# A change to a kernel

A Trainium2 kernel in Tile for eight cores. Each change is traced through the code before it is run; then its result is given, and at the end why.

## The inputs

From the reference program:

~~~python
D_MODEL = 1024
BATCH = 1
SEQ = 2048
DEPTH = 1
EPS = 1e-6
GRID_W = 64
D_MIX = D_MODEL
GLA_HEADS = 4
GLA_DK = 64
GLA_DV = 128
GLA_KEY_WIDTH = GLA_HEADS * GLA_DK
GLA_WIDTH = GLA_HEADS * GLA_DV
GLA_GATE_RANK = 16
GLA_GATE_NORM = 16.0
GLA_CHUNK = 64
ATT_HEADS = 8
ATT_KV_HEADS = 2
ATT_HEAD_DIM = 64
ATT_WIDTH = ATT_HEADS * ATT_HEAD_DIM
ATT_KV_WIDTH = ATT_KV_HEADS * ATT_HEAD_DIM
Q_BLOCK = 128
ROPE_THETA = 10000.0
N_GROUPS = 8
EXPERTS_PER_GROUP = 8
N_EXPERTS = N_GROUPS * EXPERTS_PER_GROUP
TOP_K = 2
D_EXPERT = 512
MOE_BLOCK = 128
IN_SIZES = (GLA_KEY_WIDTH, GLA_KEY_WIDTH, GLA_WIDTH, GLA_WIDTH,
            GLA_GATE_RANK, GLA_GATE_RANK,
            ATT_WIDTH, ATT_KV_WIDTH, ATT_KV_WIDTH)
D_IN = 2336
kernel_name = "hymba_gla_axialgqa_hmoe_encoder"
_drawn_inputs = setup_float32
def setup_float32(seed: int = 0) -> dict:
    key = jax.random.key(0)
    ks = jax.random.split(key, 24)
    f32 = jnp.float32
    L = DEPTH
    def nrm(k, shape, scale):
        return jax.random.normal(k, shape, f32) * scale
    def gain(k, shape):
        return 1.0 + 0.02 * jax.random.normal(k, shape, f32)
    return {
        "x": nrm(ks[0], (BATCH, SEQ, D_MODEL), 1.0),
        "norm1_gain": gain(ks[1], (L, D_MODEL)),
        "w_in": nrm(ks[2], (L, D_MODEL, D_IN), D_MODEL ** -0.5),
        "gla_up_fwd": nrm(ks[3], (L, GLA_GATE_RANK, GLA_KEY_WIDTH), GLA_GATE_RANK ** -0.5),
        "gla_up_fwd_bias": nrm(ks[4], (L, GLA_KEY_WIDTH), 0.1),
        "gla_up_bwd": nrm(ks[5], (L, GLA_GATE_RANK, GLA_KEY_WIDTH), GLA_GATE_RANK ** -0.5),
        "gla_up_bwd_bias": nrm(ks[6], (L, GLA_KEY_WIDTH), 0.1),
        "gla_out_gain": gain(ks[7], (L, GLA_DV)),
        "q_norm_gain": gain(ks[8], (L, ATT_HEAD_DIM)),
        "k_norm_gain": gain(ks[9], (L, ATT_HEAD_DIM)),
        "att_out_gain": gain(ks[10], (L, ATT_WIDTH)),
        "w_out": nrm(ks[11], (L, D_MIX, D_MODEL), D_MIX ** -0.5),
        "norm2_gain": gain(ks[12], (L, D_MODEL)),
        "w_group": nrm(ks[13], (L, D_MODEL, N_GROUPS), D_MODEL ** -0.5),
        "b_group": nrm(ks[14], (L, N_GROUPS), 0.01),
        "w_expert": nrm(ks[15], (L, D_MODEL, N_EXPERTS), D_MODEL ** -0.5),
        "b_expert": nrm(ks[16], (L, N_EXPERTS), 0.01),
        "w_gate": nrm(ks[17], (L, N_EXPERTS, D_MODEL, D_EXPERT), D_MODEL ** -0.5),
        "w_up": nrm(ks[18], (L, N_EXPERTS, D_MODEL, D_EXPERT), D_MODEL ** -0.5),
        "w_down": nrm(ks[19], (L, N_EXPERTS, D_EXPERT, D_MODEL), D_EXPERT ** -0.5),
        "final_gain": gain(ks[20], (D_MODEL,)),
    }
def setup_float32(seed=0):
    import zlib
    import numpy as np
    out = dict(_drawn_inputs(seed))
    spreads = {}
    factors = {'gla_up_fwd_bias': 3.561,
     'gla_up_bwd_bias': 3.391,
     'gla_out_gain': 4.837,
     'q_norm_gain': 3.353,
     'k_norm_gain': 3.331,
     'att_out_gain': 3.208,
     'norm2_gain': 3.112,
     'b_group': 5.544,
     'b_expert': 5.631,
     'final_gain': 2.943}
    for name, (base, spread) in spreads.items():
        noise = np.random.default_rng([zlib.crc32(name.encode()), seed]).standard_normal(out[name].shape)
        drawn = base * np.exp(spread * noise) if base else spread * noise
        out[name] = __import__('jax').numpy.asarray(drawn.astype(out[name].dtype))
    for name, factor in factors.items():
        out[name] = (out[name] * factor).astype(out[name].dtype)
    return out
def setup_inputs():
    return {k: jnp.asarray(v).astype(jnp.bfloat16) for k, v in setup_float32(0).items()}
~~~

## The kernel

This version passes the check below. Parts that the changes do not touch are left out, as marked.

~~~python
import numpy as np
import concourse.bass as bass
import concourse.tile as tile
from concourse import mybir
from concourse.libnrt import PhysicalAddress, get_dma_mask_from_physical, logical_to_physical_core_id
from contextlib import ExitStack
F32 = mybir.dt.float32
F16 = mybir.dt.float16
BF = mybir.dt.bfloat16
I32 = mybir.dt.int32
U32 = mybir.dt.uint32
AF = mybir.ActivationFunctionType
ALU = mybir.AluOpType
AX = mybir.AxisListType
G8 = [list(range(8))]
# ... lines 16 to 22 left out
def _tables():
    T = 2048
# ... lines 25 to 35 left out
    ct = np.zeros((8, 128, 80), np.float32)
# ... lines 37 to 50 left out
    ct = ct.reshape(8 * 128, 80)
# ... lines 52 to 69 left out
def front(tc, ins, es, pp, tap):
    nc = tc.nc
    V, S, Gp, PE = nc.vector, nc.scalar, nc.gpsimd, nc.tensor
    R = {}
# ... lines 74 to 84 left out
    S.dma_start(out=g1b[:], in_=ins["norm1_gain"][0:1, :].broadcast_to([128, 1024]))
    cst = base.tile([128, 1184], F32, name="cst")
    S.dma_start(out=cst[:], in_=cst_d[:, :])
    R["cst"] = cst
    idf = cst[:, 0:128]
    idb = base.tile([128, 128], BF, name="idb")
# ... lines 91 to 100 left out
        S.activation(out, ss, AF.Ln, bias=epst[:], scale=1.0 / n)
        S.activation(out, out, AF.Exp, scale=-0.5)
# ... lines 103 to 109 left out
    ct = base.tile([128, 80], F32, name="ct")
    S.dma_start(out=ct[:], in_=ct_d[bass.ds(pid * 128, 128), :])
    R["ct"] = ct
    rtb = base.tile([128, 2, 2, 64], F32, name="rtb")
    S.dma_start(out=rtb[:].rearrange("p a b c -> p (a b c)"), in_=rt_d[bass.ds(pid * 128, 128), :])
    qg = base.tile([128, 64], BF, name="qg")
    kg = base.tile([128, 64], BF, name="kg")
    S.dma_start(out=qg[:], in_=ins["q_norm_gain"][0:1, :].broadcast_to([128, 64]))
    S.dma_start(out=kg[:], in_=ins["k_norm_gain"][0:1, :].broadcast_to([128, 64]))
# ... lines 119 to 198 left out
    with tc.collective(replica_groups=G8, shared_outs=[KV[:]], sems=1) as cc:
        cc.remote_dma_broadcast_einops(KV[:], send[:], remote_sem=cc.sems[0], repeat="R p f -> S p R f")
        cc.wait_inc(cc.sems[0], 16, acquire=[KV[:]])
    QA = pB.tile([128, 8, 256], F16, name="QA")
    QB = pB.tile([128, 8, 256], F16, name="QB")
    for t in range(2):
# ... lines 205 to 213 left out
        tp = pp.tile([128, 8, 128], F16, name="tpq", tag="T", bufs=2)
# ... lines 215 to 217 left out
        tp = pp.tile([128, 8, 128], F16, name="tpq", tag="T", bufs=2)
        for h in range(8):
            PE.transpose(tp[:, h], qhh[:, h].rearrange("p a d -> p (a d)"), idh[:])
        S.copy(QB[:, :, ts_], tp[:])
    QD = KD = zs = upf = bif = gt = blast = qs = ks = qd = kl = E1 = dec = Vg = klN = klNv = KVc = gsend = Am = G2 = s16 = fl = ogb = None
# ... lines 223 to 243 left out
        S.dma_start(out=upb[0:16, :, 0:64], in_=ins["gla_up_fwd"][0].rearrange("r (h d) -> r h d", h=4))
        S.dma_start(out=upb[16:32, :, 64:128], in_=ins["gla_up_bwd"][0].rearrange("r (h d) -> r h d", h=4))
        V.tensor_copy(upf[:], upb[:])
        bi = pG.tile([128, 4], BF, name="bi")
        S.dma_start(out=bi[0:64, :], in_=ins["gla_up_fwd_bias"][0].rearrange("(h d) -> d h", h=4))
        S.dma_start(out=bi[64:128, :], in_=ins["gla_up_bwd_bias"][0].rearrange("(h d) -> d h", h=4))
        bif = pG.tile([128, 4], F32, name="bif")
        V.tensor_copy(bif[:], bi[:])
    def gla_b():
        nonlocal gt, blast, qs, ks, qd, kl, E1, dec, s16, fl
# ... lines 254 to 274 left out
        fl = lambda a: a.rearrange("p h t -> p (h t)")
        rmf = rm[:].rearrange("p a b -> p (a b)")
        V.tensor_tensor_scan(fl(bb[0:64]), rmf[0:64], fl(la[0:64]), 0.0, ALU.mult, ALU.add)
        V.tensor_tensor_scan(fl(bb[64:128])[:, ::-1], rmf[64:128, ::-1], fl(la[64:128])[:, ::-1], 0.0, ALU.mult, ALU.add)
# ... lines 279 to 283 left out
        for lo, ir, il in ((0, 31, 63), (64, 32, 0)):
            sl = slice(lo, lo + 64)
            V.tensor_tensor(d14[sl], b4[sl], b4[sl, :, ir:ir + 1].broadcast_to([64, 16, 64]), ALU.subtract)
            V.tensor_tensor(d34[sl], b4[sl, :, il:il + 1].broadcast_to([64, 16, 64]), b4[sl], ALU.subtract)
            V.tensor_copy(blast[sl], b4[sl, :, il])
# ... lines 289 to 298 left out
        Gp.tensor_tensor(qd[:], QD[:], E2[:], ALU.mult)
        dec = pB.tile([128, 4, 4], F32, name="dec")
        S.activation(dec[:].rearrange("p h n -> p (h n)"), blast[:], AF.Exp, scale=s16)
    def gla_c():
        nonlocal Vg
        Vg = pB.tile([128, 2, 512], F32, name="Vg")
        for t in range(2):
            ps = pp.tile([128, 512], F32, name="ps_gv", tag="G", bufs=1)
            proj_nat(ps[:], t, 512, 512)
            S.copy(Vg[:, t], ps[:])
# ... lines 309 to 319 left out
    def gla_d():
        nonlocal KVc, gsend
        KVc = pB.tile([128, 4, 4, 128], F32, name="KVc")
        for t in range(2):
            for c in range(2):
# ... lines 325 to 328 left out
                if c == 0:
                    S.copy(KVc[:, t * 2 + c], ps[:])
# ... lines 331 to 336 left out
        V.tensor_reduce(gsend[:, 512:516], bl4, AX.X, ALU.add)
        for eng, lo, order in ((V, 0, (0, 1, 2, 3)), (Gp, 64, (3, 2, 1, 0))):
            sl = slice(lo, lo + 64)
            prev = KVc[sl, order[0]]
            for n in order[1:]:
                eng.tensor_tensor(gs[sl], prev, bc(dec[sl, :, n], 2, 128), ALU.mult)
                eng.tensor_tensor(gs[sl], gs[sl], KVc[sl, n], ALU.add)
                prev = gs[sl]
    def gla_e():
        nonlocal Am
        Am = []
        mk = pB.tile([128, 2, 128], I32, name="mk")
        V.tensor_copy(mk[:], cst[:, 128:384].rearrange("p (a c) -> p a c", a=2))
        Ab = gt["g1"][:].rearrange("p h t -> p (h t)")[:, 0:512].rearrange("p (h c) -> p h c", h=4)
        Gp.memset(Ab, 0.0)
        for t in range(2):
            A2 = pB.tile([128, 4, 128], F32, name=f"A{t}")
            Gp.memset(A2[:], 0.0)
            ts_ = slice(t * 128, (t + 1) * 128)
# ... lines 356 to 363 left out
    def gla_f():
        nonlocal G2, ogb
        ogb = pB.tile([128, 128], BF, name="ogb")
        S.dma_start(out=ogb[:], in_=ins["gla_out_gain"][0:1, :].broadcast_to([128, 128]))
        G2 = pB.tile([128, 2, 512], F32, name="G2")
        for t in range(2):
# ... lines 370 to 378 left out
            Gp.tensor_tensor(G2[:, t].rearrange("p (h e) -> p h e", h=4), den[:].rearrange("p (h e) -> p h e", h=4),
                             bc(ogb[:], 1, 4), ALU.mult)
            yield
    pH = pX = GST = st = None
    def exchange():
        nonlocal pH, pX, GST, st
# ... lines 385 to 388 left out
        pX = tc.alloc_tile_pool(name="gstx", bufs=1, side="right")
        R["pools"], R["pH"] = (pT, pB), pH
        R["pp"] = pp
        GST = pX.tile([128, 8, 516], F32, name="GST")
        with tc.collective(replica_groups=G8, shared_outs=[GST[:]], sems=1) as cc:
            cc.remote_dma_broadcast_einops(GST[:], gsend[:], remote_sem=cc.sems[0], repeat="R p f -> S p R f")
            cc.wait_inc(cc.sems[0], 16, acquire=[GST[:]])
        st = [pH.tile([128, 4, 128], F32, name=f"st{n}") for n in range(4)]
    aob = pB.tile([128, 512], BF, name="aob")
    S.dma_start(out=aob[:], in_=ins["att_out_gain"][0:1, :].broadcast_to([128, 512]))
    R["xs"] = xs
    mT = [base.tile([128, 2, 8, 128], BF, name=f"mT{t}") for t in range(2)]
    att_rs = [base.tile([128, 1], F32, name=f"att_rs{t}") for t in range(2)]
    att_ss = [base.tile([128, 4], F32, name=f"att_ss{t}") for t in range(2)]
    R["mT"], R["att_rs"] = mT, att_rs
    def kA(v, half, q2, ab, rows=slice(0, 128)):
        j = half * 4 + q2 * 2
        return KV[rows, j:j + 2, v * 512 + ab * 256:v * 512 + ab * 256 + 256]
    nms, Oalls = {}, {}
    Sx, Px, Tx, Cx = {}, {}, {}, {}
    def st_S(u):
        t, hp, half, hh = u
        ts_ = slice(t * 128, (t + 1) * 128)
# ... lines 412 to 416 left out
        for q2 in range(2):
            rows = slice(q2 * 64, q2 * 64 + 64)
            PE.matmul(S_[:, q2 * 512:(q2 + 1) * 512], QB[rows, hp * 2 + hh, ts_], kA(v, half, q2, 1, rows),
# ... lines 420 to 424 left out
        V.tensor_reduce(nm[:, hh, half:half + 1], S_[:], AX.X, ALU.max, negate=True)
        Pt = Px[u] = pT.tile([128, 1024], F16, name="Pt", bufs=3)
        S.activation(Pt[:], S_[:], AF.Exp, bias=nm[:, hh, half:half + 1])
    def st_T(u, i):
        Pt = Px.pop(u)
        tp = pp.tile([128, 8, 128], F16, name="tpp", tag="T", bufs=2)
        for k in range(8):
            PE.transpose(tp[:, k], Pt[:, k * 128:(k + 1) * 128], idh[:])
        PT = Cx[u] = pT.tile([128, 8, 128], F16, name="PT", bufs=3)
        (S.copy if i % 4 == 3 else V.tensor_copy)(PT[:], tp[:])
    def st_P(u, i):
        t, hp, half, hh = u
        v = hp // 2
        PT = Cx.pop(u)
# ... lines 439 to 443 left out
        S.copy(Oalls[t, hp][:, hh, half], Ot[:])
    def att_pair(t, hp):
# ... lines 446 to 467 left out
        if hp == 3:
            tot = pT.tile([128, 1], F32, name="ao_tot")
            V.tensor_reduce(tot[:], att_ss[t][:], AX.X, ALU.add)
            rsq(att_rs[t][:], tot[:], 512)
    wops = {}
    def w_op_a(t, src, k0, nk):
        hl_ = wops[t, k0] = pT.tile([128, 2, nk * 128], BF, name=f"wop{nk}")
        S.copy(hl_[:, 0], src)
        V.tensor_tensor(hl_[:, 1], src, hl_[:, 0], ALU.subtract)
    def w_op_b(t, k0, nk):
        hl_ = wops.pop((t, k0))
        tp = pp.tile([128, 2, nk, 128], BF, name="tpw", tag="T", bufs=2)
        for hl in range(2):
            for k in range(nk):
                PE.transpose(tp[:, hl, k], hl_[:, hl, k * 128:(k + 1) * 128], idb[:])
        V.tensor_copy(mT[t][:, :, k0:k0 + nk], tp[:])
    def gla_states():
        Lj = GST[:, :, 512:516].rearrange("p j h -> p h j")
        Wl = pX.tile([128, 4, 8, 8], F32, name="Wl")
        Ws = pX.tile([128, 4, 8], F32, name="Ws")
        Bt = ct[:, 0:64]
        for h in range(4):
            Gp.tensor_tensor(Wl[:, h], Bt.rearrange("p (j i) -> p j i", j=8), bc(Lj[:, h], 1, 8), ALU.mult)
        V.tensor_reduce(Ws[:], Wl[:], AX.X, ALU.add)
        S.activation(Ws[:], Ws[:], AF.Exp, scale=s16)
        V.tensor_tensor(Ws[:], Ws[:], bc(ct[:, 64:72], 1, 4), ALU.mult)
        Sin = pX.tile([128, 4, 128], F32, name="Sin")
# ... lines 495 to 501 left out
        for eng, lo, order in ((Gp, 64, (3, 2, 1, 0)), (V, 0, (0, 1, 2, 3))):
            sl = slice(lo, lo + 64)
            S.copy(st[order[0]][sl], Sin[sl])
            for a, b in zip(order[:-1], order[1:]):
                src = (Sin if a == order[0] else st[a])[sl]
                eng.tensor_tensor(st[b][sl], src, bc(dec[sl, :, a], 2, 128), ALU.mult)
                eng.tensor_tensor(st[b][sl], st[b][sl], KVc[sl, a], ALU.add)
    def gla_out(t):
# ... lines 510 to 519 left out
        S.copy(og[:], psf)
        S.activation(sq[:], psf, AF.Square)
        ss = pT.tile([128, 4], F32, name="ogss")
        V.tensor_reduce(ss[:], sq[:].rearrange("p (h e) -> p h e", h=4), AX.X, ALU.add)
        rs = pT.tile([128, 4], F32, name="ogrs")
        rsq(rs[:], ss[:], 128)
        Gp.tensor_tensor(sq[:], og[:], G2[:, t], ALU.mult)
        Gp.tensor_tensor(G2[:, t].rearrange("p (h e) -> p h e", h=4), sq[:].rearrange("p (h e) -> p h e", h=4),
                         bc(rs[:], 2, 128), ALU.mult)
    def filler():
# ... lines 530 to 539 left out
        pX.release()
        R["pR1b"] = tc.alloc_tile_pool(name="ring1b", bufs=1, side="right")
        R["load"](None, 4)
# ... lines 543 to 563 left out
        R["cc"].remote_dma_broadcast_einops(R["infs"][0][:], R["info"][0][:], remote_sem=R["cc"].sems[1],
                                            repeat="R p f -> S p R f")
# ... lines 566 to 571 left out
    late = []
    with tc.manual_schedule(engines={mybir.EngineType.PE}):
        st_S(units[0])
        st_S(units[1])
        for i, u in enumerate(units):
# ... lines 577 to 581 left out
            while late and late[0][0] <= i:
                late.pop(0)[1]()
# ... lines 584 to 586 left out
            if half == 1 and hh == 1:
                att_pair(t, hp)
                late.append((i + 3, lambda t=t, hp=hp: w_op_b(t, 4 + hp, 1)))
        for _ in fill:
            pass
        for _, f in late:
            f()
    return R
def weight_ring(tc, ins, R):
    nc = tc.nc
    V, S, Gp = nc.vector, nc.scalar, nc.gpsimd
    base = R["base"]
    pR = R["pR"] = tc.alloc_tile_pool(name="ring", bufs=1, side="right")
    pL = R["pL"] = tc.alloc_tile_pool(name="tail", bufs=1, side="right")
    N1, N2 = R["ring"] = RING
# ... lines 602 to 609 left out
    R["h_all"] = nc.dram_tensor("h_all", [2, 1024, 1024], BF)
    R["info"] = [pL.tile([128, 8], F32, name=f"info{t}") for t in range(2)]
    for t in range(2):
        Gp.memset(R["info"][t][:], 0.0)
    R["infs"] = [base.tile([128, 8, 8], F32, name=f"infs{t}") for t in range(2)]
# ... lines 615 to 619 left out
    def load(late, upto, after=None):
        while R["wnext"] < upto:
            m = R["wnext"]
            slot = (m + 2) % (N1 + 2 + N2)
            if slot >= N1 and "pR1b" not in R or slot >= N1 + 2 and late is None:
                return
            pool, tag, n = (pR, "w1", N1) if slot < N1 else (R["pR1b"], "w1b", 2) if slot < N1 + 2 else (late, "w2", N2)
            e, kind = m // 3, m % 3
            src = ins[("w_gate", "w_up", "w_down")[kind]][0, bass.ds(pid * 8 + e, 1)]
# ... lines 629 to 632 left out
            if after is not None:
                Gp.tensor_copy(t[:, 0, 0:1], after)
            d = nc.sync.dma_start(out=t[:], in_=src.rearrange("o (k p) c -> p (o k) c", p=128))
            if after is not None:
# ... lines 637 to 643 left out
    def landing(late):
# ... lines 645 to 647 left out
        pool, tag, n = (pR, "w1", N1) if slot < N1 else (R["pR1b"], "w1b", 2) if slot < N1 + 2 else (late, "w2", N2)
        return pool.tile([128, 4, 1024], BF, name="land", tag=tag, bufs=n)
    R["landing"] = landing
    def weights(e, late):
        load(late, 3 * e + 3)
        return [R["wt"][3 * e + j] for j in range(3)]
    R["weights"], R["load"] = weights, load
    def start(after):
        for j in range(2):
            Gp.tensor_copy(wout[j][:, 0, 0:1], after)
# ... lines 658 to 664 left out
        Gp.tensor_copy(g2T[:], g2b[:])
        nc.sync.dma_start(out=fgb[:], in_=ins["final_gain"][:].unsqueeze(0).broadcast_to([128, 1024]))
        Gp.tensor_tensor(wrf[:], wr[:], bc(g2T[:], 2, 72), ALU.mult)
        Gp.tensor_copy(wr2[:, 0], wrf[:])
        Gp.tensor_tensor(wr2[:, 1], wrf[:], wr2[:, 0], ALU.subtract)
        load(None, N1 - 2)
    R["start"] = start
def tail_h(tc, R, pp, tap, t):
    nc = tc.nc
    V, S, Gp, PE = nc.vector, nc.scalar, nc.gpsimd, nc.tensor
    pL, mT, wout, xs = R["pL"], R["mT"][t], R["wout"], R["xs"]
    h = R["h"] = pL.tile([128, 1024], F32, name="h")
    for part in range(2):
        ps = pp.tile([128, 1024], F32, name="ps_h", tag="S", bufs=2)
        for i in range(8):
            k, hl = part * 4 + i // 2, i % 2
            for n in range(2):
                PE.matmul(ps[:, n * 512:(n + 1) * 512], mT[:, hl, k], wout[part][:, k % 4, n * 512:(n + 1) * 512],
# ... lines 683 to 691 left out
    for n in range(2):
        c = slice(n * 512, n * 512 + 512)
        V.scalar_tensor_tensor(h[:, c], ps[:, c], R["att_rs"][t][:], h[:, c], ALU.mult, ALU.add)
        S.copy(hb[:, 0, c], h[:, c])
    for n in range(2):
        c = slice(n * 512, n * 512 + 512)
        V.tensor_tensor(hb[:, 1, c], h[:, c], hb[:, 0, c], ALU.subtract)
    hd = R["h_all"][t]
    if t == 0:
        R["ccm"] = tc.collective(replica_groups=G8, shared_outs=[hd, R["infs"][0][:]], sems=2)
        cc = R["cc"] = R["ccm"].__enter__()
        cc.remote_dma_broadcast_einops(hd, hb[:, 0], remote_sem=cc.sems[0], repeat="R p f -> S (R p) f")
    yield
def tail_route(tc, R, pp, tap, t, hook=None):
    nc = tc.nc
    V, S, Gp, PE = nc.vector, nc.scalar, nc.gpsimd, nc.tensor
    pL, h, hb, idb, info, oh64, brow = R["pL"], R["h"], R["hb"], R["idb"], R["info"], R["oh64"], R["brow"]
    IOT = R["cst"][:, 640:1152]
# ... lines 710 to 716 left out
    for hl in range(2):
        tp = pp.tile([128, 8, 128], BF, name="tpm", tag="T", bufs=2)
        for k in range(8):
            PE.transpose(tp[:, k], hb[:, hl, k * 128:(k + 1) * 128], idb[:])
        (V.tensor_copy if hl == 0 else S.copy)(hT[:, hl], tp[:])
        yield
    pl = pp.tile([128, 72], F32, name="ps_lg", tag="G", bufs=1)
    for j, (a, b) in enumerate(((0, 0), (0, 1), (1, 0))):
# ... lines 725 to 738 left out
    V.tensor_scalar(oh[:], IOT[:, 0:8], inf(0), None, ALU.is_equal)
# ... lines 740 to 743 left out
    V.tensor_reduce(el[:], sel[:].rearrange("p (g e) -> p e g", g=8), AX.X, ALU.add)
# ... lines 745 to 757 left out
    for j in (1, 2):
        eid = sm("eid", 1)
        V.tensor_scalar(eid[:], inf(0), 8.0, inf(j), ALU.mult, ALU.add)
        if t == 0 and j == 1:
            V.tensor_scalar(oh64[:], IOT[:, 0:64], eid[:], None, ALU.is_equal)
        else:
            V.scalar_tensor_tensor(oh64[:], IOT[:, 0:64], eid[:], oh64[:], ALU.is_equal, ALU.add)
def stage2(tc, ins, outs, R, pp, tap, late):
    nc = tc.nc
    V, S, Gp, PE = nc.vector, nc.scalar, nc.gpsimd, nc.tensor
    cst, ct, idb, idh, rsq, fgb = R["cst"], R["ct"], R["idb"], R["idh"], R["rsq"], R["fgb"]
    info, oh64, h_all, g2T = R["info"], R["oh64"], R["h_all"], R["g2T"]
    U, ONE, IOT, TOK = cst[:, 384:512], cst[:, 512:640], cst[:, 640:1152], cst[:, 1152:1168]
    PB = dict(tag="S", bufs=2)
    PT_ = dict(tag="T", bufs=2)
    PO = dict(tag="O", bufs=1)
    p2 = tc.alloc_tile_pool(name="moe", bufs=1)
    pX = tc.alloc_tile_pool(name="xg", bufs=3)
    p3 = tc.alloc_tile_pool(name="rt", bufs=1)
    iota16 = p2.tile([128, 384], F16, name="iota16")
    V.tensor_copy(iota16[:], IOT[:, 0:384])
    UB = p2.tile([128, 2, 128], BF, name="UB")
    V.tensor_copy(UB[:].rearrange("p a b -> p (a b)"), cst[:, 384:640])
    UH, ONH = UB[:, 0], UB[:, 1]
    UM = p2.tile([128, 128], BF, name="UM")
    V.tensor_tensor(UM[:], U, ONE, ALU.subtract)
    infs = R["infs"]
    R["cc"].wait_inc(R["cc"].sems[0], 16, acquire=[h_all[0]])
    R["cc"].wait_inc(R["cc"].sems[1], 16, acquire=[infs[0][:]])
    R["ccm"].__exit__(None, None, None)
    vals = p3.tile([128, 16, 12], F16, name="vals")
    V.memset(vals[:, :, 10:12], 1.0)
    V.tensor_copy(vals[:, :, 0], cst[:, 1168:1184])
    V.tensor_copy(vals[:, :, 1], TOK)
    O1 = p3.tile([128, 16, 384], F16, name="O1")
# ... lines 793 to 796 left out
    def place(t):
        c = slice(t * 8, t * 8 + 8)
        V.tensor_scalar(mem[:, c], infs[t][:, :, 0], ct[:, 72:73], None, ALU.is_equal)
        V.tensor_tensor_scan(cum[:, 0:t * 8 + 8], ONH[:, 0:t * 8 + 8], mem[:, 0:t * 8 + 8], 0.0, ALU.mult, ALU.add)
        pq = pp.tile([128, 8], F32, name="ps_pos", **PO)
        PE.matmul(pq[:], UM[:], mem[:, c], start=True, stop=False)
        PE.matmul(pq[:], ONH, cum[:, c], start=False, stop=True)
        ia = infs[t]
# ... lines 805 to 807 left out
    def onehots(t):
        c = slice(t * 8, t * 8 + 8)
        ia = infs[t]
# ... lines 811 to 813 left out
        for i in range(t * 8, t * 8 + 8):
            V.tensor_scalar(O1[:, i], iota16[:], -1.0e4, gp[:, i:i + 1], ALU.add, ALU.is_equal)
# ... lines 816 to 818 left out
        for i in range(t * 8, t * 8 + 8):
            for s in range(3):
                PE.matmul(psl[0][:, s], O1[:, i, s * 128:(s + 1) * 128], vals[:, i], start=i == 0 and s == 0,
                          stop=i == 15 and s == 2, skip_group_check=True)
    def early():
        onehots(0)
    mset = tc.manual_schedule(engines={mybir.EngineType.PE, mybir.EngineType.DVE, mybir.EngineType.Pool})
    mset.__enter__()
    with tc.collective(replica_groups=G8, shared_outs=[h_all[1], infs[1][:]], sems=2) as cc:
        th = tail_h(tc, R, pp, tap, 1)
        next(th)
        place(0)
        for _ in th:
            pass
        R["load"](late, 6)
        for _ in tail_route(tc, R, pp, tap, 1, early):
            pass
        cc.remote_dma_broadcast_einops(infs[1][:], R["info"][1][:], remote_sem=cc.sems[1], repeat="R p f -> S p R f")
        cc.remote_dma_broadcast_einops(h_all[1], R["hb"][:, 0], remote_sem=cc.sems[0], repeat="R p f -> S (R p) f")
        table(0)
        cc.wait_inc(cc.sems[1], 16, acquire=[infs[1][:]])
        cc.wait_inc(cc.sems[0], 16, acquire=[h_all[1]])
    R["load"](late, 7, after=infs[1][:, 0, 0:1])
    place(1)
    onehots(1)
    table(1)
    psl = psl[0]
    sl = p2.tile([128, 3, 12], F32, name="sl")
    sv = p2.tile([128, 3, 4], F16, name="sv")
    S.copy(sv[:, :, 0:2], psl[:, :, 0:2])
    S.copy(sv[:, :, 2:4], psl[:, :, 8:10])
    I8 = bc(IOT[:, 1:9], 1, 3)
    Ma = p3.tile([128, 3, 8], F32, name="Ma")
    Mb = p3.tile([128, 3, 8], F32, name="Mb")
    Mm = p3.tile([128, 3, 8], BF, name="Mm")
    V.tensor_tensor(Ma[:], I8, bc(psl[:, :, 2], 2, 8), ALU.is_equal)
    V.tensor_tensor(Mb[:], I8, bc(psl[:, :, 3], 2, 8), ALU.is_equal)
    V.tensor_tensor(Mm[:], Ma[:], Mb[:], ALU.add)
    pq = pp.tile([128, 3, 8], F32, name="ps_pos2", **PO)
# ... lines 858 to 860 left out
    q2 = p2.tile([128, 3, 8], F32, name="q2")
    V.tensor_copy(sl[:], psl[:])
    V.scalar_tensor_tensor(q2[:], Mm[:], -1.0e4, pq[:], ALU.mult, ALU.add)
    O2 = p2.tile([128, 8, 3, 128], F16, name="O2")
    O2T = p2.tile([128, 8, 3, 128], F16, name="O2T")
    eidx = p2.tile([128, 8], I32, name="eidx")
    ers = p2.tile([128, 8], F32, name="ers")
    X = {}
    rows = h_all[:].rearrange("t r f -> (t r) f")
    def expert_rows(es, **kw):
        e0, n = es[0], len(es)
        pe = pp.tile([128, n, 4], F32, name="ps_er", **kw)
        for e in es:
            for s in range(3):
                V.tensor_scalar(O2[:, e, s], iota16[:, 0:128], -1.0e4, q2[:, s, e:e + 1], ALU.add, ALU.is_equal)
            for s in range(3):
                PE.matmul(pe[:, e - e0], O2[:, e, s], sv[:, s], start=s == 0, stop=s == 2)
        ec = slice(e0, e0 + n)
        V.tensor_copy(eidx[:, ec], pe[:, :, 0])
        V.tensor_reduce(ers[:, ec], pe[:, :, 2:4], AX.X, ALU.add)
    def fetch(e):
        X[e] = pX.tile([128, 1024], BF, name="X")
        Gp.indirect_dma_start(out=X[e][:], out_offset=None, in_=rows,
                              in_offset=bass.IndirectOffsetOnAxis(ap=eidx[:, e:e + 1], axis=0))
    expert_rows([0], tag="T", bufs=2)
    fetch(0)
    hidx = p2.tile([128, 3], I32, name="hidx")
    V.tensor_copy(hidx[:], sl[:, :, 0])
    oi = p2.tile([128, 36], I32, name="oi")
    oif = p3.tile([128, 3], F32, name="oif")
# ... lines 891 to 897 stand in the diff
    V.tensor_tensor(oif[:], oif[:], sl[:, :, 1], ALU.add)
    V.tensor_copy(oi[:, 0:3], oif[:])
# ... lines 900 to 911 stand in the diff
    gte = p2.tile([128, 3, 8], F32, name="gte")
    V.tensor_tensor(gte[:], Ma[:], bc(gat[:, :, 0], 2, 8), ALU.mult)
    V.tensor_tensor(Mb[:], Mb[:], bc(gat[:, :, 1], 2, 8), ALU.mult)
    V.tensor_tensor(gte[:], gte[:], Mb[:], ALU.add)
    mset.__exit__(None, None, None)
    p3.release()
    pp.release()
    pp = R["pp"] = tc.alloc_tile_pool(name="pp3", bufs=1, space=bass.MemoryType.PSUM)
    PB, PT_, PO = dict(tag="S", bufs=3), dict(tag="T", bufs=1), dict(tag="O", bufs=1)
    p4 = tc.alloc_tile_pool(name="ex", bufs=2)
    Y = p4.tile([128, 8, 1024], BF, name="Y", bufs=1)
    xTs = {}
    def gather_x(e):
        xs_ = p4.tile([128, 1024], F16, name="xs")
        V.tensor_scalar(xs_[:], X.pop(e)[:], ers[:, e:e + 1], None, ALU.mult)
        px = pp.tile([128, 8, 128], F16, name="ps_x", **PO)
        xT = xTs[e] = p4.tile([128, 8, 128], BF, name="xT")
        for k in range(8):
            PE.transpose(px[:, k], xs_[:, k * 128:(k + 1) * 128], idh[:])
        V.tensor_tensor(xT[:], px[:], bc(g2T[:], 2, 128), ALU.mult)
    st_ = {}
    cn = p2.tile([128, 64], F32, name="cn")
    gc = p2.tile([128, 4, 8], F32, name="gc")
    fl = p2.tile([128, 8], F32, name="fl")
    fli = p2.tile([128, 1], I32, name="fli")
    Rot = p2.tile([128, 128], F16, name="Rot")
    RotB = p2.tile([128, 128], BF, name="RotB")
# ... lines 939 to 973 stand in the diff
            Gp.tensor_scalar(O2g[:, s], O2[:, e, s], gte[:, s, e:e + 1], None, ALU.mult)
        tp = pp.tile([128, 3, 128], F32, name="tpo", **PT_)
        for s in range(3):
            PE.matmul(tp[:, s], O2g[:, s], (idh if s < 2 else Rot)[:], start=True, stop=True)
        S.copy(O2T[:, e], tp[:])
    def gate_up(e, j):
        if j == 0:
            st_[e] = (R["weights"](e, late), pp.tile([128, 2, 4, 128], F32, name="ps_gu", **PB),
                      p4.tile([128, 4, 128], F32, name="sg"), p4.tile([128, 4, 128], BF, name="hT"))
        ws, pgu, sg, hT = st_[e]
        xT = xTs[e]
        for f in range(4):
            for k in range(8):
                PE.matmul(pgu[:, j, f], ws[j][:, k, f * 128:(f + 1) * 128], xT[:, k], start=k == 0, stop=k == 7)
        if j == 0:
            S.activation(sg[:], pgu[:, 0], AF.Silu)
        else:
            V.tensor_tensor(hT[:], sg[:], pgu[:, 1], ALU.mult)
    def down(e):
        ws, pgu, sg, hT = st_.pop(e)
        wd = ws[2]
        py = pp.tile([128, 1024], F32, name="ps_y", **PB)
        for n in range(2):
# ... lines 997 to 1003 stand in the diff
            gate_up(e, 0)
            if e < 7:
                gather_x(e + 1)
            if e < 5:
                fetch(e + 3)
            if e:
# ... lines 1010 to 1016 stand in the diff
                spare = R["landing"](late)
                merged, zf = spare[:, 0, :], spare[:, 2:4, :].rearrange("p a b -> p (a b)").bitcast(F32)
                tc.keep_in_program_order(Gp.memset(land[2][0][:, 1:4], 0.0))
                tc.keep_in_program_order(Gp.memset(land[2][1][:], 0.0))
            if e > 1:
                combine_op(e - 2)
# ... lines 1023 to 1028 stand in the diff
    with nc.allow_low_precision(reason="row numbers below 2^24"):
        tc.keep_in_program_order(V.tensor_reduce(im[:, 8:9], o2a[:, :, 1], AX.X, ALU.add))
    tc.keep_in_program_order(V.tensor_copy(im[:, 0:8], o2a[:, :, 0]))
    V.tensor_scalar(im[:], im[:], -1, None, ALU.add)
    def scatter(src, idx):
        i = Gp.indirect_dma_start(out=out2, out_offset=bass.IndirectOffsetOnAxis(ap=idx, axis=0),
                                  in_=src, in_offset=None, bounds_check=2047, oob_is_err=False).ins
        tc.declare_no_dep(i, group="scatter", reason="every scatter writes rows of its own")
        tc.add_to_no_dep_group("scatter", i)
    with tc.collective(replica_groups=G8, shared_outs=[l[:] for ls in land for l in ls], sems=3) as cc:
        for s in range(3):
            pz = pp.tile([128, 1024], F32, name="ps_z", **PB)
            z = p4.tile([128, 1024], F32, name="z", bufs=1)
            zq = p4.tile([128, 1024], BF, name="zsq", bufs=1)
            ss = p4.tile([128, 3], F32, name="zss")
            rs = p4.tile([128, 1], F32, name="zrs")
            zo = land[s][0][:, 0, :]
            for n in range(2):
                c = slice(n * 512, n * 512 + 512)
                for e in range(8):
                    PE.matmul(pz[:, c], O2T[:, e, s], Y[:, e, c], start=e == 0, stop=e == 7 and s < 2)
                if s < 2:
                    V.tensor_tensor(z[:, c], pz[:, c], H[:, s, c], ALU.add)
                    S.activation(zq[:, c], z[:, c], AF.Square, accum_out=ss[:, n:n + 1])
                else:
                    PE.matmul(pz[:, c], RotB[:], H[:, s, c], start=False, stop=True)
                    S.activation(zq[:, c], pz[:, c], AF.Square, accum_out=ss[:, n:n + 1])
            V.tensor_tensor(zf, (z if s < 2 else pz)[:], fgb[:], ALU.mult)
            V.tensor_tensor(ss[:, 2:3], ss[:, 0:1], ss[:, 1:2], ALU.add)
            rsq(rs[:], ss[:, 2:3], 1024)
            V.tensor_scalar(zo, zf, rs[:], None, ALU.mult)
            for arm in tc.SwitchCoreId([mybir.EngineType.Pool], n=128):
                rank = arm.logical % 8
                first = logical_to_physical_core_id(arm.logical - rank, arm.node_id_4)
                if rank:
                    to = PhysicalAddress.from_phys(first)
                    cc.remote_dma(land[s][rank // 4][:, rank % 4, :], land[s][0][:, 0, :], remote_sem=cc.sems[s], pid=to.pnc,
                                  routing_id=to.rid, dma_engine_mask=get_dma_mask_from_physical(int(arm) % 128, first))
                else:
                    if s == 0:
                        scatter(land[s][0][:, 0, :], oia[:, 0, s:s + 1])
                        cc.wait_entry_barrier(synchronizes=[])
                    inc = 0
                    for r in range(1, 8):
                        peer = logical_to_physical_core_id(arm.logical + r, arm.node_id_4)
                        inc += bin(get_dma_mask_from_physical(peer, first)).count("1")
                    cc.wait_inc(cc.sems[s], inc, acquire=[l[:] for l in land[s]])
                    if s < 2:
                        for r in range(1 if s == 0 else 0, 8):
                            scatter(land[s][r // 4][:, r % 4, :], oia[:, r, s:s + 1])
        l8 = [land[2][r // 4][:, r % 4, :] for r in range(8)]
        V.tensor_tensor(merged, l8[0], l8[1], ALU.add)
        for r in range(2, 8):
            V.tensor_tensor(merged, merged, l8[r], ALU.add)
        scatter(merged, im[:, 8:9])
    p4.release()
    pX.release()
    late.release()
    flag = nc.values_load(fli[0:1, 0:1], min_val=0, max_val=3)
    with tc.If(flag > 0):
        for r in range(8):
            Gp.indirect_dma_start(out=out2, out_offset=bass.IndirectOffsetOnAxis(ap=im[:, r:r + 1], axis=0),
                                  in_=land[2][r // 4][:, r % 4, :], in_offset=None, bounds_check=2047, oob_is_err=False)
        with tc.If(flag > 1):
            dense(tc, ins, outs, R, R["pp"], infs, h_all)
    p2.release()
def dense(tc, ins, outs, R, pp, inf_all, h_all):
    nc = tc.nc
    V, S, PE = nc.vector, nc.scalar, nc.tensor
    cst, idb, fgb, rsq = R["cst"], R["idb"], R["fgb"], R["rsq"]
    IOT = cst[:, 640:1152]
# ... lines 1100 to 1104 left out
    for r in range(8):
        for t in range(2):
            for j in (1, 2):
# ... lines 1108 to 1110 left out
                V.tensor_scalar(o[:], IOT[:, 0:64], eid[:], inf_all[t][:, r, j + 2:j + 3], ALU.is_equal, ALU.mult)
# ... lines 1112 to 1132 left out
    for t in range(2):
        with tc.For_i(0, NT, 1) as r:
            nc.sync.dma_start(out=hb[:], in_=h_all[t, bass.ds(r * 128, 128), :])
            V.tensor_copy(ss[:], rstd[:, bass.ds(r, 1), t])
            V.tensor_scalar(xb[:], hb[:], ss[:], None, ALU.mult)
            tp = pp.tile([128, 8, 128], BF, name="d_tp", tag="T", bufs=1)
            for k in range(8):
                PE.transpose(tp[:, k], xb[:, k * 128:(k + 1) * 128], idb[:])
            V.tensor_tensor(xT[:], tp[:], bc(R["g2T"][:], 2, 128), ALU.mult)
            V.tensor_copy(acc[:], hb[:])
            with tc.For_i(0, NE, 1) as e:
                nc.sync.dma_start(out=wg[:], in_=ins["w_gate"][0, bass.ds(e, 1)].rearrange("o (k p) c -> p (o k) c", p=128))
                nc.sync.dma_start(out=wu[:], in_=ins["w_up"][0, bass.ds(e, 1)].rearrange("o (k p) c -> p (o k) c", p=128))
                nc.sync.dma_start(out=wd[:], in_=ins["w_down"][0, bass.ds(e, 1)].rearrange("o (k p) c -> p (o k) c", p=128))
                V.tensor_copy(gcol[:], gflat[:, bass.ds(r * 128 + t * 64 + e, 1)])
                pgu = pp.tile([128, 2, 4, 128], F32, name="d_gu", tag="S", bufs=3)
                for f in range(4):
                    for j, wm in enumerate((wg, wu)):
# ... lines 1151 to 1163 left out
            nc.sync.dma_start(out=out2[bass.ds(r * 256 + t * 128, 128), :], in_=zo[:])
# ... lines 1165 to 1172 left out
def kernel(tc, ins, outs, tap=None):
# ... lines 1174 to 1176 left out
    with ExitStack() as es:
        pp = tc.alloc_tile_pool(name="pp1", bufs=1, space=bass.MemoryType.PSUM)
        R = front(tc, ins, es, pp, tap)
        pp = R["pp"]
        R["cap"], R["dense_n"] = CAP, DENSE_N
# ... lines 1182 to 1190 left out
~~~

## The check

Each version is built for the chip and then run in the instruction-level simulator with its race detector on. The run must end, and the outputs must be finite and agree with the reference within bounds. A version can fail by a data race, a semaphore race, a deadlock, NaN or inf, wrong values, a read of memory that it has not written, or a refusal by the build. The simulator fills memory that was never written with NaN and refuses most reads of bytes that still belong to an earlier tile. Tile gives a tile its slot at its first write; tiles of one tag take their slots in the order in which the code first writes them, while other ready work may be reordered; a deadlock over slots is found when the kernel is built. The race detector takes semaphore waits and drains, with what follows from them, as order. Queue order serves between TensorE's matmuls and transposes, except in the row-tile case below; on another engine it does not order a compute instruction's write after an earlier compute instruction's read, whatever the distance. It also counts as data races, when nothing orders them, two engines on one PSUM bank and 32-partition quadrant, reads included; two matmuls from different row tiles of one tiling mode into one bank and quadrant; and two Pool instructions in which different Q7 cores both read or both write the same 16 partitions, the cores being counted from each operand's start partition. A wait on an engine's compute instruction covers its earlier compute instructions. Most reads of SBUF or PSUM bytes last written under another tensor's name are refused, padding included.

## Change 1, to the kernel above

~~~diff
--- before.py
+++ after.py
@@ -891,7 +891,6 @@
     expert_rows([1, 2], tag="T", bufs=2)
     fetch(1)
     fetch(2)
-    R["load"](late, sum(R["ring"]) + 2, after=X[1][:, 0:1])
     pc = pp.tile([128, 64], F32, name="ps_cnt", **PO)
     PE.matmul(pc[:], ONE, oh64[:], start=True, stop=True)
     V.tensor_scalar(oif[:], sl[:, :, 10], -1.0e6, 1.0e6, ALU.mult, ALU.add)
@@ -900,12 +899,13 @@
     V.memset(oi[:, 3:4], 0)
     V.tensor_copy(oi[:, 4:36].bitcast(F16), pc[:])
     H = p2.tile([128, 3, 1024], BF, name="H")
-    for s in range(3):
-        Gp.indirect_dma_start(out=H[:, s, :], out_offset=None, in_=rows,
-                              in_offset=bass.IndirectOffsetOnAxis(ap=hidx[:, s:s + 1], axis=0))
     oia = p2.tile([128, 8, 36], I32, name="oia")
     with tc.collective(replica_groups=G8, shared_outs=[oia[:]], sems=1) as cc:
         cc.remote_dma_broadcast_einops(oia[:], oi[:], remote_sem=cc.sems[0], repeat="R p f -> S p R f")
+        R["load"](late, sum(R["ring"]) + 2, after=X[1][:, 0:1])
+        for s in range(3):
+            Gp.indirect_dma_start(out=H[:, s, :], out_offset=None, in_=rows,
+                                  in_offset=bass.IndirectOffsetOnAxis(ap=hidx[:, s:s + 1], axis=0))
         cc.wait_inc(cc.sems[0], 16, acquire=[oia[:]])
     gat = p3.tile([128, 3, 2], F32, name="gat")
     V.tensor_tensor(gat[:], sl[:, :, 4:8:2], sl[:, :, 5:9:2], ALU.add)
@@ -939,35 +939,36 @@
     tv = p2.tile([128, 2], F16, name="tv")
     o2 = p2.tile([128, 2], I32, name="o2")
     o2a = p2.tile([128, 8, 2], I32, name="o2a")
-    V.tensor_reduce(cn[:], oia[:, :, 4:36].bitcast(F16).rearrange("p r c -> p c r"), AX.X, ALU.add)
-    V.tensor_reduce(gc[:, 0], cn[:].rearrange("p (g e) -> p g e", e=8), AX.X, ALU.add)
-    V.tensor_scalar(gc[:, 1], gc[:, 0], 0.5, -256.0, ALU.mult, ALU.add)
-    V.tensor_scalar(gc[:, 1], gc[:, 1], 0.0, None, ALU.max)
-    V.scalar_tensor_tensor(gc[:, 2], IOT[:, 0:8], ct[:, 72:73], gc[:, 1], ALU.is_lt, ALU.mult)
-    V.tensor_reduce(fl[:, 3:5], gc[:, 1:3], AX.X, ALU.add)
-    V.tensor_tensor(fl[:, 5:6], fl[:, 4:5], TOK[:, 0:1], ALU.add)
-    V.tensor_scalar(fl[:, 6:7], fl[:, 5:6], 127.5, None, ALU.is_lt)
-    kof = p2.tile([128, 2], I32, name="kof")
-    V.tensor_copy(kof[:, 0:1], fl[:, 5:6])
-    V.tensor_scalar(kof[:, 1:2], kof[:, 0:1], 127, None, ALU.bitwise_and)
-    V.tensor_copy(fl[:, 7:8], kof[:, 1:2])
-    V.tensor_scalar(Rot[:], iota16[:, 0:128], fl[:, 7:8], sl[:, 2, 10:11], ALU.is_equal, ALU.mult)
-    V.tensor_copy(RotB[:], Rot[:])
-    V.scalar_tensor_tensor(tv[:, 0:1], sl[:, 2, 1:2], 1.0, sl[:, 2, 10:11], ALU.add, ALU.mult)
-    V.tensor_tensor(tv[:, 1:2], tv[:, 0:1], fl[:, 6:7], ALU.mult)
-    V.tensor_reduce(fl[:, 0:1], cn[:], AX.X, ALU.max)
-    V.tensor_reduce(fl[:, 1:2], gc[:, 0], AX.X, ALU.max)
-    V.tensor_scalar(fl[:, 2:3], fl[:, 1:2], 2.0 * R["cap"][1] + 0.5, None, ALU.is_gt)
-    V.scalar_tensor_tensor(fl[:, 2:3], fl[:, 0:1], R["cap"][0] + 0.5, fl[:, 2:3], ALU.is_gt, ALU.max)
-    V.tensor_scalar(fl[:, 1:2], fl[:, 3:4], R["cap"][2] + 0.5, None, ALU.is_gt)
-    V.scalar_tensor_tensor(fli[:], fl[:, 2:3], 2.0, fl[:, 1:2], ALU.mult, ALU.add)
     def third_rows():
+        V.tensor_reduce(cn[:], oia[:, :, 4:36].bitcast(F16).rearrange("p r c -> p c r"), AX.X, ALU.add)
+        V.tensor_reduce(gc[:, 0], cn[:].rearrange("p (g e) -> p g e", e=8), AX.X, ALU.add)
+        V.tensor_scalar(gc[:, 1], gc[:, 0], 0.5, -256.0, ALU.mult, ALU.add)
+        V.tensor_scalar(gc[:, 1], gc[:, 1], 0.0, None, ALU.max)
+        V.scalar_tensor_tensor(gc[:, 2], IOT[:, 0:8], ct[:, 72:73], gc[:, 1], ALU.is_lt, ALU.mult)
+        V.tensor_reduce(fl[:, 3:5], gc[:, 1:3], AX.X, ALU.add)
+        V.tensor_tensor(fl[:, 5:6], fl[:, 4:5], TOK[:, 0:1], ALU.add)
+        V.tensor_scalar(fl[:, 6:7], fl[:, 5:6], 127.5, None, ALU.is_lt)
+        kof = p2.tile([128, 2], I32, name="kof")
+        V.tensor_copy(kof[:, 0:1], fl[:, 5:6])
+        V.tensor_scalar(kof[:, 1:2], kof[:, 0:1], 127, None, ALU.bitwise_and)
+        V.tensor_copy(fl[:, 7:8], kof[:, 1:2])
+        V.tensor_scalar(Rot[:], iota16[:, 0:128], fl[:, 7:8], sl[:, 2, 10:11], ALU.is_equal, ALU.mult)
+        V.tensor_copy(RotB[:], Rot[:])
+        V.scalar_tensor_tensor(tv[:, 0:1], sl[:, 2, 1:2], 1.0, sl[:, 2, 10:11], ALU.add, ALU.mult)
+        V.tensor_tensor(tv[:, 1:2], tv[:, 0:1], fl[:, 6:7], ALU.mult)
+        V.tensor_reduce(fl[:, 0:1], cn[:], AX.X, ALU.max)
+        V.tensor_reduce(fl[:, 1:2], gc[:, 0], AX.X, ALU.max)
+        V.tensor_scalar(fl[:, 2:3], fl[:, 1:2], 2.0 * R["cap"][1] + 0.5, None, ALU.is_gt)
+        V.scalar_tensor_tensor(fl[:, 2:3], fl[:, 0:1], R["cap"][0] + 0.5, fl[:, 2:3], ALU.is_gt, ALU.max)
+        V.tensor_scalar(fl[:, 1:2], fl[:, 3:4], R["cap"][2] + 0.5, None, ALU.is_gt)
+        V.scalar_tensor_tensor(fli[:], fl[:, 2:3], 2.0, fl[:, 1:2], ALU.mult, ALU.add)
         pr = pp.tile([128, 2], F32, name="ps_rot", **PT_)
         PE.matmul(pr[:], Rot[:], tv[:], start=True, stop=True)
         V.tensor_copy(o2[:], pr[:])
-        with tc.collective(replica_groups=G8, shared_outs=[o2a[:]], sems=1) as cc:
-            cc.remote_dma_broadcast_einops(o2a[:], o2[:], remote_sem=cc.sems[0], repeat="R p f -> S p R f")
-            cc.wait_inc(cc.sems[0], 16, acquire=[o2a[:]])
+        cm = tc.collective(replica_groups=G8, shared_outs=[o2a[:]], sems=1)
+        cc = cm.__enter__()
+        cc.remote_dma_broadcast_einops(o2a[:], o2[:], remote_sem=cc.sems[0], repeat="R p f -> S p R f")
+        return cm, cc
     def combine_op(e):
         O2g = p4.tile([128, 3, 128], F16, name="O2g")
         for s in range(3):
@@ -997,7 +998,7 @@
             for f in range(4):
                 PE.matmul(py[:, n * 512:(n + 1) * 512], hT[:, f], wd[:, f, n * 512:(n + 1) * 512], start=f == 0, stop=f == 3)
         S.copy(Y[:, e], py[:])
-    with tc.manual_schedule(engines={mybir.EngineType.PE}):
+    with tc.manual_schedule(engines={mybir.EngineType.PE, mybir.EngineType.DVE, mybir.EngineType.Pool}):
         gather_x(0)
         expert_rows([3, 4, 5, 6, 7], **PT_)
         for e in range(8):
@@ -1010,7 +1011,7 @@
                 down(e - 1)
             gate_up(e, 1)
             if e == 3:
-                third_rows()
+                cm, cc = third_rows()
             if e == 7:
                 land = [[R["landing"](late) for _ in range(2)] for _ in range(3)]
                 land = land[1:] + land[:1]
@@ -1023,6 +1024,8 @@
         combine_op(6)
         down(7)
         combine_op(7)
+        cc.wait_inc(cc.sems[0], 16, acquire=[o2a[:]])
+        cm.__exit__(None, None, None)
     tc.keep_in_program_order(S.preload_act_table_set("natural_log_exp_and_others"))
     out2 = outs[0][0]
     im = p2.tile([128, 9], I32, name="im")
~~~

### Trace

1. Hunks in order.
- Hunk 1 moves `R["load"](late, sum(R["ring"]) + 2, after=X[1][:, 0:1])` from before the `ps_cnt` matmul into the `oia` collective, after the broadcast. It touches the ring tags `w1` and `w2`.
- Hunk 2 (same block) moves the three gathers into `H` inside that collective, before `cc.wait_inc(cc.sems[0], 16, acquire=[oia[:]])`.
- Hunk 3 moves the chain `cn`, `gc`, `fl`, `kof`, `Rot`, `RotB`, `tv`, `fli` into `third_rows()`. The `o2a` collective is entered by hand, and the function returns `cm, cc` without waiting.
- Hunk 4 widens the loop's `manual_schedule` from PE to PE, DVE and Pool.
- Hunk 5 binds `cm, cc = third_rows()` at `e == 3`.
- Hunk 6 puts `cc.wait_inc(cc.sems[0], 16, acquire=[o2a[:]])` and `cm.__exit__` after `combine_op(7)`.

2. Hunk 1, the moved load. Does it read something not yet written? `after` is `X[1][:, 0:1]`, written by `fetch(1)`, which stands above it in both versions. The load writes one column of each new ring tile with `Gp.tensor_copy(t[:, 0, 0:1], after)` and then fills it from the sync queue. Slot arithmetic: `slot = (m + 2) % (N1 + 2 + N2)`, so the bound N1+N2 + 2 ends at m = N1+N2+1, whose slot is N1+N2+3 mod (N1+N2+2) = 1, and m = N1+N2 takes slot 0. Weight m = 0 begins at slot 2, so slots 0 and 1 have not yet held a weight. Their earlier holder is set up in left-out lines. The last printed use of `wout` is in `tail_h` for t = 1, traced well before, and needs nothing after this point. No wait cycle shows here.

3. Hunk 2, the `H` gathers. The index `hidx` is written by `V.tensor_copy(hidx[:], sl[:, :, 0])`, above. The rows come from `h_all`, both halves of which were acquired earlier (`acquire=[h_all[0]]`, `acquire=[h_all[1]]`). `H` is first read by `V.tensor_tensor(z[:, c], pz[:, c], H[:, s, c], ALU.add)` near the end, under its own name. The `oia` semaphore counts only the broadcast: 16 is its full increment, and a gather carries its own Tile dependency. The broadcast is traced before the gathers, so the Pool order does not put the gathers ahead of it. Closed by the order of these lines.

4. Hunk 3, operands inside `third_rows`. `oia` is acquired by its own wait before the loop. `sl`, `iota16`, `tv`, `o2`, `o2a`, `cn`, `gc` and `fl` live in `p2`, which is released last. `IOT`, `TOK` and `ct` are base tiles. `p3`, which was released before the loop, is not among the operands. `kof` is still a tile of `p2`, taken after `p4` opened, and is 8 bytes per partition. The instructions are the same ones on VectorE; legality does not change. `pr` keeps tag `T` with one buffer; its reader `V.tensor_copy(o2[:], pr[:])` follows immediately.

5. Who reads the values that moved? Readers of `fli`: `nc.values_load(fli[0:1, 0:1], ...)`, after the loop. `RotB`: `PE.matmul(pz[:, c], RotB[:], H[:, s, c], ...)`, after the loop. `tv`: inside `third_rows`. `Rot`: the `pr` matmul inside `third_rows`, and also `combine_op`, in `PE.matmul(tp[:, s], O2g[:, s], (idh if s < 2 else Rot)[:], start=True, stop=True)`. The s = 2 trip of every `combine_op` call reads `Rot`. The question is whether each call comes after `third_rows`.

6. The loop by hand, with its body order: `gate_up(e, 0)`, `gather_x(e + 1)`, `fetch(e + 3)`, `down(e - 1)`, `gate_up(e, 1)`, `third_rows` if e == 3, landings if e == 7, `combine_op(e - 2)` if e > 1.
- e = 0 and e = 1: no `combine_op`, no `third_rows`.
- e = 2: `if e > 1` holds, so `combine_op(0)` runs. At s = 0 and 1 it multiplies by `idh`; at s = 2 it multiplies by `Rot`. `third_rows` has not been called.
- e = 3: `third_rows()` writes `Rot` with `V.tensor_scalar(Rot[:], iota16[:, 0:128], ...)`, and then `combine_op(1)` reads it.
- e = 7: `combine_op(5)`; after the loop `combine_op(6)` and `combine_op(7)`. These follow the write.

So one call, `combine_op(0)` at e = 2, reads `Rot` before any write.

7. Does another line write `Rot` earlier? Before the change the write stood straight after the tile declarations, ahead of the loop. The diff deletes that block, and the only remaining write is in `third_rows`. `Rot = p2.tile([128, 128], F16, name="Rot")` alone puts nothing in it. PE is under `manual_schedule`, so the matmul of e = 2 is not moved past the one of e = 3. Tile takes dependencies from the access history in trace order, so the later write becomes a write after this read, not its producer. The read therefore meets a tile that nothing has written and that has not even received its slot, as that happens at the first write. This is certain on every schedule.

8. Hunk 4, DVE and Pool order. Could it close a cycle? At e = 7 the Pool memsets of `land[2]` come before `combine_op(5)`'s `O2g` work. After `land = land[1:] + land[:1]`, `land[2]` holds the first two landings, m = 24 and 25 if all 24 weights are loaded; their slots wait on the weights m = 24 − R and 25 − R for ring size R. R is not printed, so which expert held them cannot be said. `down(6)` is already traced ahead of them, which covers weights through m = 20.

9. Hunk 6, the late wait. The semaphore receives one broadcast and one wait of 16. `o2a` is first read at `V.tensor_reduce(im[:, 8:9], o2a[:, :, 1], ...)`, after the wait and `cm.__exit__`. The name `cc` is not rebound between e = 3 and the wait, as the later `with ... as cc` comes after it. `fetch(7)` at e = 4 and the weight loads inside the open collective write other tiles.

10. Weighing. The collective moves and the late wait hold on the printed lines. The fault is the stationary/moving use of `Rot` in `combine_op(0)` at e = 2, one trip before `third_rows` writes it. It is forecast as a read of memory never written. A secondary possibility is that the missing slot is reported by the build, or that NaN is what gets named, but the cause is the same unwritten tile.

Verdict before the run: it reads memory that it has not written, or goes out of bounds (chance of passing: 3 in 100).

### Result

The version read memory that it had not written, or went out of bounds.

~~~text
concourse.bass_interp.WorkerFailure: Worker process crashed during simulation: 1 (exit code 1), 3 (exit code 1), 4 (exit code 1), 8 (exit code 1)
Worker 1 raised RuntimeError: Attempt to read data for sbuf tensor Rot_2637 (id: 365) accessed memory that's potentially conflicting with
- KV_314 (line 198, id: 48)
(The other workers' errors are in this exception's `raised`, and on stderr.)
~~~

## Trying a fix

Step 6 found it: worker 1's refused read of `Rot_2637` (id 365) is `combine_op(0)`'s. Its bytes still count as `KV_314`'s (line 198, id 48). A repair must put the `Rot` write before that call; calling `third_rows` at `e == 2` does so and keeps the chain in the loop.

~~~diff
--- before.py
+++ after.py
@@ -1011,5 +1011,5 @@
                 down(e - 1)
             gate_up(e, 1)
-            if e == 3:
+            if e == 2:
                 cm, cc = third_rows()
             if e == 7:
~~~

At trip 2 `third_rows` now stands before `combine_op(0)`, so every `combine_op` reads a written `Rot`. `oia`, `sl` and `gte` are ready in trace order, tag `T` is freed by the copy to `o2`, and no tile is added. The remaining risk is a fault that the crash hid: the hand-entered collective stays open over more gathers and loads, with Pool and VectorE in fixed order. No cycle shows on the printed lines. Chance of passing: 82 in 100.

The patched version passed the check.

The pass confirms that the early read of `Rot` was the fault and that the open collective hid no other one in this check; the patched version was not run on a chip. The patch cures the fault. It gives up one trip between the `oia` broadcast and VectorE's first read of `oia`. Starting the combines one trip later would also mend it. The trip number was the only hunk, so the pass tests it alone.

## Why change 1 failed

The deciding rule is the check's: most reads of SBUF or PSUM bytes last written under another tensor's name are refused, this matmul's read of `Rot` included. In the kernel before the change, the block stood ahead of the loop and protected the same matmul.

A chip would be harmed too: by the code, expert 0's `O2T[:, 0, 2]` would be formed from leftover bytes and feed the s = 2 sum. How far the output would move is not run.

The trace in hindsight. The forecast was right. Steps 6 and 7 decided it.

Step 7's remark that `Rot` "has not even received its slot" follows the rule of the first write, and the message does not say when the slot was given. It must not be taken to mean that the read has no address: the message names an earlier owner of the bytes.

Step 5's list of the readers of `Rot` is incomplete: it omits `V.tensor_copy(RotB[:], Rot[:])`, which stands right after the write and is harmless. Step 10's "stationary/moving use" is loose: in `combine_op` `Rot` is the moving operand.

Step 8 leaned on the unprinted ring size and left the landing slots open. A deadlock over slots is found when the kernel is built, and the failing version was built and reached the simulator, so it had already shown that there is none. The patched version keeps those lines and passed, so no cycle closes there. The same pass bears out the late wait of step 9. The first result settles step 10's doubt: the simulator refused the read, not the build, and no NaN was named.

To carry over. When a block of writes is moved into a function called on one loop trip, list every reader of each tile it writes, conditional operands included, and find the first trip on which each runs.
